# Shorter weight-splitting lead in the PEER query projection, with GpSimd taking more of the low parts, plus removal of the probe hooks

A Trainium2 kernel in raw Bass, reviewed for correctness before it was run.

## The reference

~~~python
import jax, jax.numpy as jnp
from jax import lax
import numpy as np
D_MODEL = 1024
BATCH = 1
SEQ = 512
DEPTH = 1
MEM_LEN = 256
EPS = 1e-6
GLA_HEADS = 4
GLA_DV = D_MODEL // (2 * GLA_HEADS)
GLA_DK = GLA_DV // 2
GLA_LOWRANK = 16
GLA_GATE_NORM = 16.0
GLA_CHUNK = 64
CONV_WIDTH = 4
SB_HEADS = 8
SB_DH = D_MODEL // (2 * SB_HEADS)
SB_BLOCK = 128
GLA_QK_W = GLA_HEADS * GLA_DK
GLA_V_W = GLA_HEADS * GLA_DV
SB_W = SB_HEADS * SB_DH
MIX_W = GLA_V_W + SB_W
CONV_W = 2 * GLA_QK_W + GLA_V_W
IN_COLS = CONV_W + GLA_V_W + GLA_LOWRANK + 3 * SB_W
X_HEADS = 4
X_DH = D_MODEL // X_HEADS
PEER_HEADS = 8
PEER_NKEYS = 128
PEER_N = PEER_NKEYS * PEER_NKEYS
PEER_DKEY = 256
PEER_TOPK = 16
PEER_TOKEN_BLOCK = 128
kernel_name = "hybrid_gla_stickbreak_peer_block"
def rms_norm(x, g):
    xf = x.astype(jnp.float32)
    y = xf * lax.rsqrt(jnp.mean(xf * xf, axis=-1, keepdims=True) + EPS)
    return (y * g.astype(jnp.float32)).astype(x.dtype)
def split_heads(a, n_heads):
    b, t, w = a.shape
    return a.reshape(b, t, n_heads, w // n_heads).transpose(0, 2, 1, 3)
def merge_heads(a):
    b, h, t, d = a.shape
    return a.transpose(0, 2, 1, 3).reshape(b, t, h * d)
def causal_short_conv(x, w):
    kw = w.shape[0]
    t = x.shape[1]
    xp = jnp.pad(x, ((0, 0), (kw - 1, 0), (0, 0)))
    y = sum(xp[:, k:k + t] * w[k] for k in range(kw))
    return jax.nn.silu(y)
def gla_chunked(q, k, v, log_decay):
    dtype = v.dtype
    b, h, t, dk = q.shape
    dv = v.shape[-1]
    c = GLA_CHUNK
    n = t // c
    def to_chunks(a):
        return a.astype(jnp.float32).reshape(b, h, n, c, a.shape[-1]).transpose(2, 0, 1, 3, 4)
    qc, kc, vc, gc = map(to_chunks, (q * dk ** -0.5, k, v, log_decay))
    causal = jnp.tril(jnp.ones((c, c), dtype=bool))
    def step(state, inp):
        qi, ki, vi, gi = inp
        cum = jnp.cumsum(gi, axis=2)
        cum_last = cum[:, :, -1, :]
        o_inter = jnp.einsum('bhcd,bhde->bhce', qi * jnp.exp(cum), state)
        diff = cum[:, :, :, None, :] - cum[:, :, None, :, :]
        decay = jnp.exp(jnp.where(causal[:, :, None], diff, -jnp.inf))
        scores = jnp.einsum('bhid,bhjd,bhijd->bhij', qi, ki, decay)
        o_intra = jnp.einsum('bhij,bhje->bhie', scores, vi)
        k_dec = ki * jnp.exp(cum_last[:, :, None, :] - cum)
        new_state = jnp.exp(cum_last)[..., None] * state + jnp.einsum('bhcd,bhce->bhde', k_dec, vi)
        return new_state, o_inter + o_intra
    s0 = jnp.zeros((b, h, dk, dv), jnp.float32)
    _, out = lax.scan(step, s0, (qc, kc, vc, gc))
    return out.transpose(1, 2, 0, 3, 4).reshape(b, h, t, dv).astype(dtype)
def stick_breaking_attention(q, k, v):
    b, h, t, d = q.shape
    scale = d ** -0.5
    outs = []
    for blk in range(t // SB_BLOCK):
        t0 = blk * SB_BLOCK
        t1 = t0 + SB_BLOCK
        qb, kb, vb = q[:, :, t0:t1], k[:, :, :t1], v[:, :, :t1]
        z = jnp.einsum('bhtd,bhsd->bhts', qb, kb).astype(jnp.float32) * scale
        strict = jnp.arange(t1)[None, :] < jnp.arange(t0, t1)[:, None]
        log_beta = jax.nn.log_sigmoid(z)
        log_one_minus = jnp.where(strict, jax.nn.log_sigmoid(-z), 0.0)
        tail = lax.cumsum(log_one_minus, axis=3, reverse=True) - log_one_minus
        weights = jnp.where(strict, jnp.exp(log_beta + tail), 0.0)
        outs.append(jnp.einsum('bhts,bhsd->bhtd', weights.astype(vb.dtype), vb))
    return jnp.concatenate(outs, axis=2)
def memory_cross_attention(hn, mn, w_q, w_kv, w_o):
    b, t, _ = hn.shape
    m = mn.shape[1]
    q = (hn @ w_q).reshape(b, t, X_HEADS, X_DH)
    k, v = jnp.split(mn @ w_kv, 2, axis=-1)
    k = k.reshape(b, m, X_HEADS, X_DH)
    v = v.reshape(b, m, X_HEADS, X_DH)
    s = jnp.einsum('bthd,bmhd->bhtm', q, k).astype(jnp.float32) * X_DH ** -0.5
    p = jax.nn.softmax(s, axis=-1).astype(v.dtype)
    o = jnp.einsum('bhtm,bmhd->bthd', p, v).reshape(b, t, X_HEADS * X_DH)
    return o @ w_o
def peer_ffn(xn, w_q, sub_keys, u, v):
    b, t, d = xn.shape
    q = (xn @ w_q).reshape(b, t, PEER_HEADS, 2, PEER_DKEY // 2)
    s = jnp.einsum('bthpk,hpnk->bthpn', q, sub_keys).astype(jnp.float32)
    top_s, top_i = lax.top_k(s, PEER_TOPK)
    cand_s = top_s[..., 0, :, None] + top_s[..., 1, None, :]
    cand_i = top_i[..., 0, :, None] * PEER_NKEYS + top_i[..., 1, None, :]
    cand_s = cand_s.reshape(b, t, PEER_HEADS, PEER_TOPK * PEER_TOPK)
    cand_i = cand_i.reshape(b, t, PEER_HEADS, PEER_TOPK * PEER_TOPK)
    best_s, best_pos = lax.top_k(cand_s, PEER_TOPK)
    expert_idx = jnp.take_along_axis(cand_i, best_pos, axis=-1)
    gates = jax.nn.softmax(best_s, axis=-1).astype(xn.dtype)
    hk = PEER_HEADS * PEER_TOPK
    n_blk = (b * t) // PEER_TOKEN_BLOCK
    xf = xn.reshape(n_blk, PEER_TOKEN_BLOCK, d)
    idx = expert_idx.reshape(n_blk, PEER_TOKEN_BLOCK, hk)
    gf = gates.reshape(n_blk, PEER_TOKEN_BLOCK, hk)
    def block(args):
        xb, ib, gb = args
        act = jax.nn.gelu(jnp.einsum('td,ted->te', xb, u[ib]))
        return jnp.einsum('te,ted->td', gb * act, v[ib])
    out = lax.map(block, (xf, idx, gf))
    return out.reshape(b, t, d)
def setup_inputs(seed: int = 0) -> dict:
    key = jax.random.key(seed)
    ks = jax.random.split(key, 21)
    f32 = jnp.float32
    def nrm(k, shape, scale):
        return jax.random.normal(k, shape, f32) * scale
    def gain(k, shape):
        return 1.0 + 0.02 * jax.random.normal(k, shape, f32)
    return {
        "x": nrm(ks[0], (BATCH, SEQ, D_MODEL), 1.0),
        "mem": nrm(ks[1], (BATCH, MEM_LEN, D_MODEL), 1.0),
        "mix_norm_g": gain(ks[2], (DEPTH, D_MODEL)),
        "w_in": nrm(ks[3], (DEPTH, D_MODEL, IN_COLS), D_MODEL ** -0.5),
        "gla_conv_w": nrm(ks[4], (DEPTH, CONV_WIDTH, CONV_W), CONV_WIDTH ** -0.5),
        "gla_gate_w": nrm(ks[5], (DEPTH, GLA_LOWRANK, GLA_QK_W), GLA_LOWRANK ** -0.5),
        "gla_gate_b": nrm(ks[6], (DEPTH, GLA_QK_W), 0.1),
        "gla_out_norm_g": gain(ks[7], (DEPTH, GLA_DV)),
        "sb_out_norm_g": gain(ks[8], (DEPTH, SB_W)),
        "w_out": nrm(ks[9], (DEPTH, MIX_W, D_MODEL), MIX_W ** -0.5),
        "xattn_norm_g": gain(ks[10], (DEPTH, D_MODEL)),
        "mem_norm_g": gain(ks[11], (DEPTH, D_MODEL)),
        "w_xq": nrm(ks[12], (DEPTH, D_MODEL, X_HEADS * X_DH), D_MODEL ** -0.5),
        "w_xkv": nrm(ks[13], (DEPTH, D_MODEL, 2 * X_HEADS * X_DH), D_MODEL ** -0.5),
        "w_xo": nrm(ks[14], (DEPTH, X_HEADS * X_DH, D_MODEL), (X_HEADS * X_DH) ** -0.5),
        "ffn_norm_g": gain(ks[15], (DEPTH, D_MODEL)),
        "peer_w_q": nrm(ks[16], (DEPTH, D_MODEL, PEER_HEADS * PEER_DKEY), D_MODEL ** -0.5),
        "peer_sub_keys": nrm(ks[17], (DEPTH, PEER_HEADS, 2, PEER_NKEYS, PEER_DKEY // 2), (PEER_DKEY // 2) ** -0.5),
        "peer_u": nrm(ks[18], (DEPTH, PEER_N, D_MODEL), D_MODEL ** -0.5),
        "peer_v": nrm(ks[19], (DEPTH, PEER_N, D_MODEL), PEER_HEADS ** -0.5),
        "final_norm_g": gain(ks[20], (D_MODEL,)),
    }
def reference(x, mem, mix_norm_g, w_in, gla_conv_w, gla_gate_w, gla_gate_b, gla_out_norm_g,
              sb_out_norm_g, w_out, xattn_norm_g, mem_norm_g, w_xq, w_xkv, w_xo, ffn_norm_g,
              peer_w_q, peer_sub_keys, peer_u, peer_v, final_norm_g):
    h = x
    c1 = CONV_W
    c2 = c1 + GLA_V_W
    c3 = c2 + GLA_LOWRANK
    c4 = c3 + SB_W
    c5 = c4 + SB_W
    for l in range(DEPTH):
        xn = rms_norm(h, mix_norm_g[l])
        proj = xn @ w_in[l]
        gla_qkv, gla_og, gla_low, sb_q, sb_k, sb_v = jnp.split(proj, [c1, c2, c3, c4, c5], axis=-1)
        gla_qkv = causal_short_conv(gla_qkv, gla_conv_w[l])
        g_q, g_k, g_v = jnp.split(gla_qkv, [GLA_QK_W, 2 * GLA_QK_W], axis=-1)
        log_decay = jax.nn.log_sigmoid((gla_low @ gla_gate_w[l] + gla_gate_b[l]).astype(jnp.float32)) / GLA_GATE_NORM
        o_gla = gla_chunked(split_heads(g_q, GLA_HEADS), split_heads(g_k, GLA_HEADS),
                            split_heads(g_v, GLA_HEADS), split_heads(log_decay, GLA_HEADS))
        o_gla = merge_heads(rms_norm(o_gla, gla_out_norm_g[l])) * jax.nn.silu(gla_og)
        o_sb = stick_breaking_attention(split_heads(sb_q, SB_HEADS), split_heads(sb_k, SB_HEADS),
                                        split_heads(sb_v, SB_HEADS))
        o_sb = rms_norm(merge_heads(o_sb), sb_out_norm_g[l])
        h = h + jnp.concatenate([o_gla, o_sb], axis=-1) @ w_out[l]
        h = h + memory_cross_attention(rms_norm(h, xattn_norm_g[l]), rms_norm(mem, mem_norm_g[l]),
                                       w_xq[l], w_xkv[l], w_xo[l])
        h = h + peer_ffn(rms_norm(h, ffn_norm_g[l]), peer_w_q[l], peer_sub_keys[l], peer_u[l], peer_v[l])
    return rms_norm(h, final_norm_g)
_drawn_inputs = setup_inputs
def setup_inputs(seed=0):
    import zlib
    import numpy as np
    out = dict(_drawn_inputs(seed))
    spreads = {}
    factors = {'gla_gate_b': 4.031,
     'gla_out_norm_g': 4.199,
     'sb_out_norm_g': 3.213,
     'xattn_norm_g': 8.0,
     'mem_norm_g': 7.178,
     'ffn_norm_g': 21.274,
     'final_norm_g': 8.721}
    for name, (base, spread) in spreads.items():
        noise = np.random.default_rng([zlib.crc32(name.encode()), seed]).standard_normal(out[name].shape)
        drawn = base * np.exp(spread * noise) if base else spread * noise
        out[name] = __import__('jax').numpy.asarray(drawn.astype(out[name].dtype))
    for name, factor in factors.items():
        out[name] = (out[name] * factor).astype(out[name].dtype)
    return out
~~~

## The kernel before

This version passed the check below.

Parts that the change does not touch are left out, as marked.

~~~python
from contextlib import ExitStack
import numpy as np
import concourse.bass as bass
from concourse import mybir
F32 = mybir.dt.float32
F32R = mybir.dt.float32r
U32 = mybir.dt.uint32
ALU = mybir.AluOpType
ACT = mybir.ActivationFunctionType
AX = mybir.AxisListType
P = 128
D = 1024
DC = D // P
T = 512
TB = T // P
M = 256
MB = M // P
EPS = 1e-6
GH, GDK, GDV, LOWRANK = 4, 64, 128, 16
GATE_NORM = 16.0
CONV = 4
CONV_BLOCKS = (2 * GH * GDK + GH * GDV) // P
SH, SD = 8, 64
XH, XD = 4, 256
PH, NKEYS, TOPK = 8, 128, 16
HP = 2 * PH
SLOTS = PH * TOPK
HALF = T // 2
NEG = -3.0e38
LEVELS = [64, 32, 16, 8, 4, 2, 1]
Q_CONV, Q_OG, Q_SBQ, Q_SBK, Q_SBV, Q_OUT, Q_XK, Q_XV, Q_XQ, Q_XO, Q_PQ = 0, 2, 3, 4, 5, 6, 8, 10, 12, 14, 16
NQUADS = 20
NTILES = 4 * NQUADS
RAW, SPLIT = 4, 8
V_MIX, V_XA, V_MEM, V_FFN, V_CONV, V_GATEB, V_GLAG, V_SBG = 0, 8, 16, 24, 32, 64, 66, 67
NVEC = 71
C_ID, C_ONES, C_TRI, C_IOTA16 = 0, 128, 256, 384
NCONST = 400
SOFF = [0, 512, 896, 1152]
SLEN = [512, 384, 256, 128]
STOT = 1280
# ... lines 42 to 47 left out
class Groups:
# ... lines 49 to 57 left out
            else:
                counts.dve += 1
                self.value.append(counts.dve)
            self.who.append(who)
        counts.full += len(plan)
    def bank(self, name):
        return self.at[name] % self.banks
    def full(self, name):
        return self.base + self.at[name] + 1
    def read(self, name):
        n = self.at[name]
        return self.who[n], self.value[n]
    def before(self, name):
        n = self.at[name] - self.banks
        return None if n < 0 else (self.who[n], self.value[n])
def layer(nc, A, out, stop_after=None, probe=None):
    top = ExitStack()
    def sem(name):
        return top.enter_context(nc.semaphore(name))
    def sb(stack, name, shape, dt=F32):
        return stack.enter_context(nc.sbuf_tensor(name, shape, dt))
    psum_full = sem("psum_full")
    act_evac = sem("act_evac")
    dve_evac = sem("dve_evac")
    evac = {"act": act_evac, "dve": dve_evac}
    act_chain, dve_chain, pool_chain = sem("act_chain"), sem("dve_chain"), sem("pool_chain")
    tile_loaded = [sem(f"tile_loaded{s}") for s in range(RAW)]
    w_hi_done, w_split = sem("w_tile_hi"), sem("w_tile_split")
    small_loaded = sem("small_loaded")
    stored = sem("stored")
    C = Counts()
    loads = [0]
    steps = {"act": 0, "dve": 0, "pool": 0}
    chains = {"act": act_chain, "dve": dve_chain, "pool": pool_chain}
    def link(eng, who, ins):
        steps[who] += 1
        ins.then_inc(chains[who], 1)
        eng.wait_ge(chains[who], steps[who])
    psum = [top.enter_context(nc.psum_tensor(f"bank{b}", [P, 512], F32)) for b in range(8)]
    iota_t = sb(top, "iota", [P, P])
    slot_t = sb(top, "slot_t", [P, 3, T])
    main = ExitStack()
    const = sb(main, "const", [P, NCONST])
    vec = sb(main, "vec", [P, NVEC])
    act_t = sb(main, "act_t", [P, DC, T])
    ident = const[:, C_ID:C_ID + P]
    ones = const[:, C_ONES:C_ONES + P]
# ... lines 105 to 107 left out
    h_scratch = nc.dram_tensor("h_scratch", [P, TB, D], F32, kind="Internal").ap()
    xf_scratch = nc.dram_tensor("xf_scratch", [P, 2, DC, HALF], F32, kind="Internal").ap()
# ... lines 110 to 112 left out
    def load_tile(sp, n):
        if n >= NTILES:
            return
        if n >= RAW:
            sp.wait_ge(w_split, n - RAW + 1)
        sp.dma_start(w_raw[:, n % RAW], A["w_tiles"][:, n]).then_inc(tile_loaded[n % RAW], 16)
    def load_tiles(sp, a, b):
        for n in range(a, b):
            load_tile(sp, n + RAW)
    def tile_hi(act, w, n, first):
        act.wait_ge(tile_loaded[n % RAW], 16 * (n // RAW + 1))
        if n - SPLIT >= first:
            act.wait_ge(psum_full, tile_last[n - SPLIT])
        nc.scalar.activation(w[0][:, n % SPLIT], w_raw[:, n % RAW], ACT.Identity).then_inc(w_hi_done, 1)
    def tile_lo(queue, w, n, engine=nc.vector):
        queue.wait_ge(w_hi_done, n + 1)
        engine.tensor_tensor(w[1][:, n % SPLIT], w_raw[:, n % RAW], w[0][:, n % SPLIT].bitcast(F32),
                                ALU.subtract).then_inc(w_split, 1)
    def pair(stack, name, shape):
        return sb(stack, name + "_hi", shape, F32R), sb(stack, name + "_lo", shape, F32R)
    def opened(pe, g, name):
        old = g.before(name)
# ... lines 135 to 139 left out
        eng.wait_ge(evac[who], value)
    x_block = [sem(f"x_block{t}") for t in range(TB)]
    ssq = sb(main, "ssq", [P, TB])
    with nc.Block() as block:
        @block.sync
        def _(sp):
            for t in range(TB):
                sp.dma_start(h[:, t], A["x"][:, t]).then_inc(x_block[t], 16)
            sp.dma_start(const[:], A["const"]).then_inc(small_loaded, 16)
            sp.dma_start(iota_t[:], A["iota"]).then_inc(small_loaded, 16)
            sp.dma_start(vec[:], A["vec"]).then_inc(small_loaded, 16)
            for n in range(RAW):
                load_tile(sp, n)
            sp.wait_ge(small_loaded, 48)
    loads[0] = 48
    def rsqrt_mean(dve, stack, name, var, n):
        pass
    def norm_transpose(name, src, nt, width, gain_at, dst, chunk0=0, parts=None, summed=None, loaded=None):
        nc_chunks = width // P
        stack = ExitStack()
        sq = sb(stack, name + "_sq", [P, width])
        stat = sb(stack, name + "_stat", [P, 5, nt])
        xs = sb(stack, name + "_xs", [P, nt, width])
        total = stat[:, 0, :] if summed is None else summed
        a_sum, a_sqrt, d_scaled = sem(name + "_sum"), sem(name + "_sqrt"), sem(name + "_scaled")
        a_hi, d_lo = sem(name + "_hi_done"), sem(name + "_lo_done")
        plan = [((t, c), "dve") for t in range(nt) for c in range(0, nc_chunks, 4)]
        g = Groups(C, plan)
        sums = nt if summed is None else 0
        with nc.Block() as block:
            @block.scalar
            def _(act):
                if summed is None:
                    for t in range(nt):
                        if loaded:
# ... lines 175 to 187 left out
            def _(dve):
# ... lines 189 to 198 left out
                def scale(t):
                    nc.vector.tensor_scalar(xs[:, t, :], src[:, t, :], stat[:, 4, t:t + 1], None,
                                            ALU.mult).then_inc(d_scaled, 1)
                def low_part(t):
# ... lines 203 to 222 left out
            def _(pe):
                for t in range(nt):
                    pe.wait_ge(d_scaled, t + 1)
                    for c in range(0, nc_chunks, 4):
# ... lines 227 to 230 left out
                        last.then_inc(psum_full, 1)
        stack.close()
    def three(bank, lhs, rhs, start, stop):
        nc.tensor.matmul(bank, lhs(1), rhs(0), start=start, stop=False)
        nc.tensor.matmul(bank, lhs(0), rhs(1), start=False, stop=False)
        return nc.tensor.matmul(bank, lhs(0), rhs(0), start=False, stop=stop)
    def projected(pe, g, name, w, tile, x, n):
        bank = opened(pe, g, name)
        pe.wait_ge(w_split, tile + 1)
        for c in range(DC):
            last = three(bank[:, 0:n], lambda s: w[s][:, tile % SPLIT, c, :], lambda s: x[s][:, c, :], c == 0, c == DC - 1)
        last.then_inc(psum_full, 1)
    def projected_natural(pe, g, name, w, q, x, t):
        bank = opened(pe, g, name)
        pe.wait_ge(w_split, 4 * q + 4)
        e = 4 * q % SPLIT
        for c in range(DC):
# ... lines 248 to 278 left out
    with nc.Block() as block:
# ... lines 280 to 285 left out
        def _(pe):
            pe.wait_ge(small_loaded, loads[0] + 32)
            bank = opened(pe, g, "low")
            for c in range(DC):
                last = nc.tensor.matmul(bank[0:LOWRANK, :], w_low[:, c, :], act_t[:, c, :],
                                        start=(c == 0), stop=(c == DC - 1))
            last.then_inc(psum_full, 1)
# ... lines 293 to 301 left out
            for t in range(TB):
                projected_natural(pe, g, ("og", t), w, Q_OG, x2, t)
            for q, name in ((Q_SBQ, "sq"), (Q_SBK, "sk")):
                for n in range(4):
# ... lines 306 to 309 left out
        def _(dve):
            for n in range(SPLIT):
                tile_lo(dve, w, n)
            for n in range(CONV_BLOCKS):
# ... lines 314 to 317 left out
                dve.wait_ge(psum_full, g.full(("conv", n)))
                link(dve, "dve", nc.vector.tensor_scalar(y, x[:], tap(CONV - 1), None, ALU.mult))
                for back in range(1, CONV - 1):
                    link(dve, "dve", nc.vector.scalar_tensor_tensor(
# ... lines 322 to 324 left out
                nc.vector.scalar_tensor_tensor(out=y[:, back:], in0=x[:, 0:T - back], scalar=tap(0), in1=y[:, back:],
                                               op0=ALU.mult, op1=ALU.add).then_inc(dve_evac, 1)
                tile_lo(dve, w, n + SPLIT)
            for n in range(4 * Q_SBK, 4 * Q_OUT):
                tile_lo(dve, w, n)
            for n in range(4):
                dve.wait_ge(psum_full, g.full(("sk", n)))
                nc.vector.tensor_copy(s_k[:, n, :], psum[g.bank(("sk", n))][:]).then_inc(dve_evac, 1)
            for t in range(TB):
                dve.wait_ge(psum_full, g.full(("sv", t)))
                nc.vector.tensor_copy(s_v[:, t, :], psum[g.bank(("sv", t))][:]).then_inc(dve_evac, 1)
        @block.scalar
        def _(act):
            for n in range(SPLIT):
                tile_hi(act, w, n, 0)
            act.wait_ge(psum_full, g.full("low"))
            nc.scalar.activation(low[:], psum[g.bank("low")][0:LOWRANK, :], ACT.Identity).then_inc(act_evac, 1)
            for n in range(CONV_BLOCKS):
                if n == 4:
                    for m in range(2):
                        act.wait_ge(psum_full, g.full(f"gate{m}"))
                        nc.scalar.activation(zg[:, m, :], psum[g.bank(f"gate{m}")][:], ACT.Identity,
                                             bias=vec[:, V_GATEB + m:V_GATEB + m + 1]).then_inc(act_evac, 1)
                wait_read(act, g, ("conv", n))
                nc.scalar.activation(qkv[:, n, :], conv[:, n % 2, :], ACT.Silu).then_inc(conv_silu, 1)
                tile_hi(act, w, n + SPLIT, 0)
            for t in range(TB):
                act.wait_ge(psum_full, g.full(("og", t)))
                nc.scalar.activation(og[:, t, :], psum[g.bank(("og", t))][:], ACT.Silu).then_inc(act_evac, 1)
            for n in range(4 * Q_SBK, 4 * Q_SBV):
                tile_hi(act, w, n, 0)
            for n in range(4):
                act.wait_ge(psum_full, g.full(("sq", n)))
                nc.scalar.activation(s_q[:, n, :], psum[g.bank(("sq", n))][:], ACT.Identity,
                                     scale=float(SD) ** -0.5).then_inc(act_evac, 1)
                tile_hi(act, w, 4 * Q_SBV + n, 0)
    loads[0] += 32
    stage.close()
    if probe:
        probe("proj", dict(qkv=qkv, zg=zg, og=og, s_q=s_q, s_k=s_k, s_v=s_v))
    stage = ExitStack()
    masks = sb(stage, "masks", [P, len(LEVELS) + 1, P], U32)
    cum = sb(stage, "cum", [P, 2, TB, P])
    lv_e = sb(stage, "lv_e", [P, 2, 2 * T])
    lv_q = sb(stage, "lv_q", [P, 2, 2, T])
    lv_k = sb(stage, "lv_k", [P, 2, 2, T])
    q_s = sb(stage, "q_s", [P, 2, T])
    q_in = sb(stage, "q_in", [P, 2, T])
    k_dec = sb(stage, "k_dec", [P, 2, T])
    k_nat = sb(stage, "k_nat", [P, 2, TB, P])
    dec = sb(stage, "dec", [P, 2, TB])
    v_nat = sb(stage, "v_nat", [P, TB, GH * GDV])
    scores = sb(stage, "scores", [P, GH, TB, P])
    state = sb(stage, "state", [P, 2, 2, GDV])
    o_gla = sb(stage, "o_gla", [P, TB, GH * GDV])
    gst = sb(stage, "gst", [P, 5, TB * GH])
    tmp = lv_e[:].rearrange("p a b -> p (a b)")
    NL = len(LEVELS)
    names = ["gl_mask", "gl_abs", "gl_ln", "gl_cum", "gl_diff", "gl_exp", "gl_fac", "gl_qin", "gl_kdiff",
             "gl_kexp", "gl_kdec", "gl_sq", "gl_var", "gl_sqrt", "gl_on", "gl_clear", "gl_qs", "gl_decay", "gl_scored"]
    S = {n: sem(n) for n in names}
# ... lines 386 to 395 left out
    with nc.Block() as block:
# ... lines 397 to 400 left out
        def _(act):
            z = zg[:].rearrange("p a b -> p (a b)")
            z2 = lv_q[:, 0].rearrange("p a b -> p (a b)")
            link(act, "act", nc.scalar.activation(z2, z, ACT.Abs))
# ... lines 405 to 436 left out
            for x in range(GH):
                act.wait_ge(psum_full, g.full(("gt", x)))
                nc.scalar.activation(act_t[:, x, :], psum[g.bank(("gt", x))][:], ACT.Identity,
                                     scale=vec[:, V_GLAG:V_GLAG + 1]).then_inc(act_evac, 1)
        @block.vector
        def _(dve):
            link(dve, "dve", nc.vector.memset(lv_k[:], 0.0))
            nc.vector.memset(lv_q[:, 1], 0.0)
            nc.vector.memset(scores[:], 0.0).then_inc(S["gl_clear"], 1)
            nc.vector.tensor_scalar(q_s[:], qkv[:, 0:2, :], float(GDK) ** -0.5, None, ALU.mult).then_inc(S["gl_qs"], 1)
            dve.wait_ge(S["gl_ln"], 1)
            zf = zg[:].rearrange("p a b -> p (a b)")
            z2 = lv_q[:, 0].rearrange("p a b -> p (a b)")
            link(dve, "dve", nc.vector.scalar_tensor_tensor(out=zf, in0=zf, scalar=0.0, in1=z2,
# ... lines 451 to 539 left out
            link(dve, "dve", nc.vector.tensor_tensor(of, of, gst[:, 4, :].unsqueeze(2).to_broadcast([P, TB * GH, GDV]),
                                                     ALU.mult))
            nc.vector.tensor_tensor(o_gla[:], o_gla[:], og[:], ALU.mult).then_inc(S["gl_on"], 1)
        @block.tensor
        def _(pe):
            for x in range(GH):
                bank = opened(pe, g, ("vt", x))
                for t in range(TB):
                    last = nc.tensor.transpose(bank[:, t * P:(t + 1) * P], qkv[:, 4 + x, t * P:(t + 1) * P], ident)
                last.then_inc(psum_full, 1)
            def level(l, q, k):
# ... lines 551 to 557 left out
            pe.wait_ge(S["gl_qs"], 1)
            level(0, q_s, qkv[:, 2:4, :])
            pe.wait_ge(S["gl_kdec"], 1)
            for x in range(2):
# ... lines 562 to 586 left out
                    last.then_inc(psum_full, 1)
                if t < TB - 1:
                    bank = opened(pe, g, ("st", t))
                    for x in range(2):
                        last = nc.tensor.matmul(bank[:, 2 * x * GDV:2 * (x + 1) * GDV], k_nat[:, x, t, :],
                                                v_nat[:, t, 2 * x * GDV:2 * (x + 1) * GDV], start=True, stop=True)
                    last.then_inc(psum_full, 1)
            pe.wait_ge(S["gl_on"], 1)
            for x in range(GH):
                bank = opened(pe, g, ("gt", x))
                for t in range(TB):
                    last = nc.tensor.transpose(bank[:, t * P:(t + 1) * P], o_gla[:, t, x * GDV:(x + 1) * GDV], ident)
                last.then_inc(psum_full, 1)
    loads[0] += 16
    stage.close()
    if probe:
        probe("gla", dict(act_t=act_t))
    stage = ExitStack()
    ZR, PR, WR, LC, LP = 4, 3, 2, 2, 3
    zb = sb(stage, "zb", [P, ZR, STOT])
    sp_ = sb(stage, "sp", [P, PR, STOT])
    wb = sb(stage, "wb", [P, WR, STOT])
    o_sb = sb(stage, "o_sb", [P, TB, SH * SD])
    s_names = ["sb_ln", "sb_sp", "sb_spm", "sb_arg", "sb_w", "sb_wm"]
    S = {n: sem(n) for n in s_names}
    plan = []
    for i in range(SH + LP):
        if i < SH:
            plan += [(("z", i, s), "dve") for s in range(TB)]
        if LC <= i < SH + LC:
            plan += [(("c", i - LC, s), "dve") for s in range(TB)]
        if i >= LP:
            plan += [(("pv", i - LP), "act")]
    g = Groups(C, plan)
    with nc.Block() as block:
        @block.tensor
        def _(pe):
            for i in range(SH + LP):
                if i < SH:
                    x, r = i // 2, slice(SD * (i % 2), SD * (i % 2) + SD)
                    for s in range(TB):
                        bank = opened(pe, g, ("z", i, s))
                        nc.tensor.matmul(bank[:, 0:SLEN[s]], s_k[r, x, s * P:(s + 1) * P], s_q[r, x, s * P:T],
                                         start=True, stop=True).then_inc(psum_full, 1)
                if LC <= i < SH + LC:
# ... lines 632 to 640 left out
                if i >= LP:
# ... lines 642 to 644 left out
                    for t in range(TB):
                        for s in range(t + 1):
                            at = SOFF[s] + (t - s) * P
                            last = nc.tensor.matmul(bank[:, t * SD:(t + 1) * SD], wb[:, n % WR, at:at + P],
                                                    s_v[:, s, n * SD:(n + 1) * SD], start=(s == 0), stop=(s == t))
                    last.then_inc(psum_full, 1)
        @block.scalar
# ... lines 652 to 696 left out
        @block.gpsimd
        def _(pool):
            def strict(buf, done):
                for s in range(TB):
                    piece = buf[:, SOFF[s]:SOFF[s] + P]
                    last = nc.gpsimd.affine_select(out=piece, in_=piece, compare_op=ALU.is_gt, fill=0.0, base=0,
                                                   pattern=[[1, P]], channel_multiplier=-1)
                last.then_inc(done, 1)
            for i in range(SH + LC):
                if i >= LC:
                    pool.wait_ge(S["sb_w"], i - LC + 1)
                    strict(wb[:, (i - LC) % WR, :], S["sb_wm"])
                if i < SH:
                    pool.wait_ge(S["sb_sp"], i + 1)
                    strict(sp_[:, i % PR, :], S["sb_spm"])
    norm_transpose("nsb", o_sb, TB, SH * SD, V_SBG, act_t, GH * GDV // P)
    stage.close()
    mixer.close()
    if probe:
        probe("sb", dict(act_t=act_t))
    def add_projection(name, q0):
        stage = ExitStack()
        x = pair(stage, name + "_x", [P, DC, T])
        w = pair(stage, name + "_w", [P, SPLIT, DC, P])
        x_hi_done, x_split = sem(name + "_x_hi"), sem(name + "_x_split")
        squares, squared = sb(stage, name + "_sq", [P, D]), sem(name + "_squared")
        g = Groups(C, [((t, half), "dve") for t in range(TB) for half in range(2)])
        for n in range(8):
            tile_last[4 * q0 + n] = g.full((TB - 1, n // 4))
        with nc.Block() as block:
            @block.sync
            def _(sp):
                load_tiles(sp, 4 * q0, 4 * q0 + 8)
            @block.tensor
            def _(pe):
# ... lines 732 to 736 left out
            def _(act):
                for t in range(TB):
                    cols = slice(t * P, (t + 1) * P)
                    nc.scalar.activation(x[0][:, :, cols], act_t[:, :, cols], ACT.Identity).then_inc(x_hi_done, 1)
                    if t < 2:
                        for n in range(4 * t, 4 * t + 4):
                            tile_hi(act, w, 4 * q0 + n, 4 * q0)
                for t in range(TB):
                    wait_read(act, g, (t, 1))
# ... lines 746 to 749 left out
            def _(dve):
                for t in range(TB):
                    cols = slice(t * P, (t + 1) * P)
                    dve.wait_ge(x_hi_done, t + 1)
                    nc.vector.tensor_tensor(x[1][:, :, cols], act_t[:, :, cols], x[0][:, :, cols].bitcast(F32),
                                            ALU.subtract).then_inc(x_split, 1)
                    if t < 2:
                        for n in range(4 * t, 4 * t + 4):
                            tile_lo(dve, w, 4 * q0 + n)
                for t in range(TB):
                    for half in range(2):
                        dve.wait_ge(psum_full, g.full((t, half)))
                        o = h[:, t, 512 * half:512 * half + 512]
                        nc.vector.tensor_tensor(o, o, psum[g.bank((t, half))][:], ALU.add).then_inc(dve_evac, 1)
        stage.close()
    add_projection("wout", Q_OUT)
    if probe:
        probe("h1", dict(h=h))
    xa = ExitStack()
    xk = sb(xa, "xk", [P, DC, M])
    xv = sb(xa, "xv", [P, MB, D])
    xq = sb(xa, "xq", [P, DC, T])
    stage = ExitStack()
    mem = sb(stage, "mem", [P, MB, D])
    mem_t = sb(stage, "mem_t", [P, DC, M])
    m2 = pair(stage, "mem", [P, DC, M])
    w = pair(stage, "w_xkv", [P, SPLIT, DC, P])
    with nc.Block() as block:
        @block.sync
        def _(sp):
            sp.dma_start(mem[:], A["mem"]).then_inc(small_loaded, 16)
            sp.wait_ge(small_loaded, loads[0] + 16)
    loads[0] += 16
# ... lines 783 to 789 left out
    with nc.Block() as block:
# ... lines 791 to 801 left out
        def _(act):
            for n in range(4 * Q_XK, 4 * Q_XQ):
                tile_hi(act, w, n, 4 * Q_XK)
        @block.vector
        def _(dve):
            for n in range(SPLIT):
                tile_lo(dve, w, 4 * Q_XK + n)
            for n in range(DC):
# ... lines 810 to 819 left out
    x2 = pair(stage, "xh", [P, DC, T])
    norm_transpose("nxa", h, TB, D, V_XA, act_t, parts=x2, summed=ssq[:])
    w = pair(stage, "w_xq", [P, SPLIT, DC, P])
    g = Groups(C, [(n, "act") for n in range(DC)])
    for n in range(8):
        tile_last[4 * Q_XQ + n] = g.full(n)
    with nc.Block() as block:
# ... lines 827 to 838 left out
        def _(act):
            for n in range(4 * Q_XQ, 4 * Q_XO):
                tile_hi(act, w, n, 4 * Q_XQ)
            for n in range(DC):
                act.wait_ge(psum_full, g.full(n))
# ... lines 844 to 850 left out
    XSCALE = float(XD) ** -0.5
# ... lines 852 to 859 left out
    with nc.Block() as block:
# ... lines 861 to 910 left out
        def _(dve):
            for i in range(XH + 1):
                if i < XH:
# ... lines 914 to 918 left out
                    link(dve, "dve", ins)
                    nc.vector.tensor_scalar(xst[:, i, 1, :], xst[:, i, 0, :], -XSCALE, None, ALU.mult).then_inc(x_max, 1)
                    wait_read(dve, g, ("s", i, 1))
                    link(dve, "dve", nc.vector.reciprocal(xst[:, i, 3, :], xst[:, i, 2, :]))
                    nc.vector.tensor_tensor(prob[:, i % 2], prob[:, i % 2],
                                            xst[:, i, 3, :].unsqueeze(2).to_broadcast([P, TB, M]),
                                            ALU.mult).then_inc(x_norm, 1)
                if i >= 1:
                    for c in range(2):
                        dve.wait_ge(psum_full, g.full(("o", i - 1, c)))
                        nc.vector.tensor_copy(act_t[:, 2 * (i - 1) + c, :],
                                              psum[g.bank(("o", i - 1, c))][:]).then_inc(dve_evac, 1)
    stage.close()
    xa.close()
    add_projection("xo", Q_XO)
    if probe:
        probe("h2", dict(h=h))
    stage = ExitStack()
    x2 = pair(stage, "xf", [P, DC, T])
    norm_transpose("nffn", h, TB, D, V_FFN, act_t, parts=x2, summed=ssq[:])
    w = pair(stage, "w_pq", [P, SPLIT, DC, P])
    ROWS, RW = 10, 8
    NC = ROWS * RW
    HS = TB * TOPK
    keys = sb(stage, "keys", [P, HP, NKEYS])
    pq = sb(stage, "pq", [P, 2, T])
    ps = sb(stage, "ps", [P, 4, TB, NKEYS])
    pw = sb(stage, "pw", [P, 2, TB, NKEYS])
    top_v = sb(stage, "top_v", [P, 4, TB, TOPK])
    top_i = sb(stage, "top_i", [P, 4, TB, TOPK], U32)
    cand = sb(stage, "cand", [P, TB, NC])
    cw = sb(stage, "cw", [P, TB, NC])
    best = sb(stage, "best", [P, TB, TOPK])
    pos = sb(stage, "pos", [P, TB, TOPK], U32)
    posx = sb(stage, "posx", [P, 2, HS], U32)
    posf = sb(stage, "posf", [P, 2, HS])
    extra = sb(stage, "extra", [P, 3, HS])
    rank = sb(stage, "rank", [P, 2, HS])
# ... lines 957 to 961 left out
    plan = []
    for i in range(HP + 1):
        if i < HP:
            plan += [(("q", i), "act")]
        if i >= 1:
            plan += [(("s", i - 1), "act")]
    plan += [(("t", t), "act") for t in range(TB)]
    g = Groups(C, plan)
    for n in range(HP):
        tile_last[4 * Q_PQ + n] = g.full(("q", n))
    with nc.Block() as block:
        @block.sync
        def _(sp):
            load_tiles(sp, 4 * Q_PQ, 4 * Q_PQ + SPLIT)
            sp.dma_start(keys[:], A["keys"]).then_inc(small_loaded, 16)
            load_tiles(sp, 4 * Q_PQ + SPLIT, 4 * Q_PQ + 2 * SPLIT)
            sp.dma_start(h_scratch, h[:]).then_inc(stored, 16)
            for half in range(2):
                sp.dma_start(xf_scratch[:, half], act_t[:, :, half * HALF:(half + 1) * HALF]).then_inc(stored, 16)
            load_tiles(sp, 4 * Q_PQ + 2 * SPLIT, NTILES)
            sp.wait_ge(stored, 48)
        @block.tensor
        def _(pe):
            for i in range(HP + 1):
                if i < HP:
                    projected(pe, g, ("q", i), w, 4 * Q_PQ + i, x2, T)
                if i >= 1:
                    if i == 1:
                        pe.wait_ge(small_loaded, loads[0] + 16)
                    wait_read(pe, g, ("q", i - 1))
                    bank = opened(pe, g, ("s", i - 1))
                    for t in range(TB):
                        last = nc.tensor.matmul(bank[:, t * P:(t + 1) * P], pq[:, (i - 1) % 2, t * P:(t + 1) * P],
                                                keys[:, i - 1, :], start=True, stop=True)
                    last.then_inc(psum_full, 1)
            pe.wait_ge(r_triple, 1)
            for t in range(TB):
                bank = opened(pe, g, ("t", t))
                for s in range(3):
                    last = nc.tensor.transpose(bank[:, s * P:(s + 1) * P], triple[:, t, s, :], ident)
                last.then_inc(psum_full, 1)
        @block.gpsimd
        def _(pool):
            pool.wait_ge(w_split, 4 * Q_PQ + SPLIT)
            for n in range(SPLIT, HP):
                tile_lo(pool, w, 4 * Q_PQ + n, nc.gpsimd)
        @block.scalar
        def _(act):
            for n in range(SPLIT):
                tile_hi(act, w, 4 * Q_PQ + n, 4 * Q_PQ)
            for i in range(HP + 1):
                if i < HP:
                    act.wait_ge(psum_full, g.full(("q", i)))
                    if i >= 2:
                        act.wait_ge(psum_full, g.full(("s", i - 2)))
                    nc.scalar.activation(pq[:, i % 2, :], psum[g.bank(("q", i))][:], ACT.Identity).then_inc(act_evac, 1)
                    if i + SPLIT < HP:
                        tile_hi(act, w, 4 * Q_PQ + i + SPLIT, 4 * Q_PQ)
                if i >= 1:
                    act.wait_ge(psum_full, g.full(("s", i - 1)))
                    if i >= 5:
                        act.wait_ge(r_top, i - 4)
                    nc.scalar.activation(ps[:, (i - 1) % 4], psum[g.bank(("s", i - 1))][:].rearrange(
                        "p (t n) -> p t n", t=TB), ACT.Identity).then_inc(act_evac, 1)
            act.wait_ge(r_diff, PH)
            nc.scalar.activation(triple[:, :, 2, :], triple[:, :, 2, :], ACT.Exp).then_inc(r_exp, 1)
            for t in range(TB):
                act.wait_ge(psum_full, g.full(("t", t)))
                nc.scalar.activation(slot_t[:, :, t * P:(t + 1) * P],
                                     psum[g.bank(("t", t))][:, 0:3 * P].rearrange("p (s t) -> p s t", s=3),
                                     ACT.Identity).then_inc(act_evac, 1)
        @block.vector
        def _(dve):
            def lockstep(*chains):
                chains = list(chains)
                while chains:
                    last = None
                    for chain in list(chains):
                        ins = next(chain, None)
                        if ins is None:
                            chains.remove(chain)
                        else:
                            last = ins
                    if last is not None:
                        link(dve, "dve", last)
            def one_after_another(*chains):
# ... lines 1048 to 1066 left out
            def combine(x):
# ... lines 1068 to 1091 left out
                pf = pos[:].rearrange("p t k -> p (t k)")
                nc.vector.tensor_scalar(posx[:, 0, :], pf, 3, None, ALU.logical_shift_right)
                yield nc.vector.tensor_scalar(posx[:, 1, :], pf, RW - 1, None, ALU.bitwise_and)
                yield nc.vector.tensor_copy(posf[:], posx[:])
                row, col = posf[:, 0, :], posf[:, 1, :]
                end, shift, moved = extra[:, 0, :], extra[:, 1, :], extra[:, 2, :]
                a, b = rank[:, 0, :], rank[:, 1, :]
                nc.vector.tensor_scalar(end, row, float(ROWS - 1), None, ALU.is_equal)
                nc.vector.tensor_scalar(shift, row, 1.0, float(RW), ALU.is_equal, ALU.mult)
                yield nc.vector.tensor_scalar(a, row, -1.0, 0.0, ALU.add, ALU.max)
                yield nc.vector.tensor_tensor(moved, end, col, ALU.mult)
                nc.vector.tensor_tensor(a, a, moved, ALU.add)
                yield nc.vector.tensor_tensor(b, col, moved, ALU.subtract)
                yield nc.vector.tensor_tensor(b, b, shift, ALU.add)
                yield nc.vector.tensor_tensor(
                    picked[:], rank[:].unsqueeze(3).to_broadcast([P, 2, HS, TOPK]),
                    iota16.unsqueeze(1).unsqueeze(1).to_broadcast([P, 2, HS, TOPK]), ALU.is_equal)
                pick = picked[:].rearrange("p s (t k) a -> p (s t) k a", k=TOPK)
                yield nc.vector.tensor_tensor(
                    pick, pick, idxf[:].rearrange("p s t a -> p (s t) a").unsqueeze(2).to_broadcast(
                        [P, 2 * TB, TOPK, TOPK]), ALU.mult)
                for s in range(2):
                    ins = nc.vector.reduce_sum(triple[:, :, s, x * TOPK:(x + 1) * TOPK],
                                               picked[:, s].rearrange("p (t k) a -> p t k a", k=TOPK), axis=AX.X)
                yield ins
            for n in range(SPLIT):
                tile_lo(dve, w, 4 * Q_PQ + n)
            lockstep(one_after_another(top(0), top(1)))
            for x in range(1, PH):
                lockstep(combine(x - 1), one_after_another(top(2 * x), top(2 * x + 1)))
            lockstep(combine(PH - 1))
            dve.wait_ge(r_exp, 1)
            gate = triple[:, :, 2, :].rearrange("p t (x k) -> p t x k", k=TOPK)
            gs4 = lambda n: gs[:, n, :].rearrange("p (t x) -> p t x", x=PH)
            link(dve, "dve", nc.vector.reduce_sum(gs4(0), gate, axis=AX.X))
            link(dve, "dve", nc.vector.reciprocal(gs[:, 1, :], gs[:, 0, :]))
            nc.vector.tensor_tensor(gate, gate, gs4(1).unsqueeze(3).to_broadcast([P, TB, PH, TOPK]),
                                    ALU.mult).then_inc(r_triple, 1)
    loads[0] += 16
    stage.close()
    main.close()
    if probe:
        probe("slot", dict(slot_t=slot_t))
    peer = ExitStack()
    NB = 4
    NT, HOT = 8, 4
    G = sb(peer, "gates", [P, NKEYS, HALF])
    raw = sb(peer, "raw", [P, 4, D])
    xs_hi = sb(peer, "xs_hi", [P, DC, HALF], F32R)
    xs_lo = sb(peer, "xs_lo", [P, DC, HALF], F32R)
    u_hi = sb(peer, "u_hi", [P, 2, DC, P], F32R)
    u_lo = sb(peer, "u_lo", [P, 2, DC, P], F32R)
    v_hi = sb(peer, "v_hi", [P, 2, D], F32R)
    v_lo = sb(peer, "v_lo", [P, 2, D], F32R)
    u_loaded = [sem(f"u_loaded{k}") for k in range(2)]
    v_loaded = [sem(f"v_loaded{k}") for k in range(2)]
    hot_ready, hot_used, g_read = sem("hot_ready"), sem("hot_used"), sem("g_read")
    u_hi_done, u_lo_done, v_hi_done, v_lo_done = (sem(x) for x in ("u_hi_done", "u_lo_done", "v_hi_done", "v_lo_done"))
# ... lines 1150 to 1153 left out
    BODIES = NKEYS // NB
    TBODIES = HALF // NT
    for half in range(2):
# ... lines 1157 to 1160 left out
        with nc.Block() as block:
# ... lines 1162 to 1165 left out
            def _(dve):
                def body(i, first):
                    for k in range(NT):
                        if not (first and k < HOT):
                            dve.wait_ge(hot_used, i * NT + (half * HALF + k + 1 - HOT))
                        col = lambda s: slot_t[:, s, bass.ds(i * NT + (t0 + k), 1)]
                        nc.vector.tensor_scalar(hot[:, k % HOT, 0, :], iota, col(0), None, ALU.is_equal)
                        nc.vector.tensor_scalar(hot[:, k % HOT, 1, :], iota, col(1), col(2), ALU.is_equal,
                                                ALU.mult).then_inc(hot_ready, 1)
# ... lines 1175 to 1428 left out
def kernel(**inputs):
# ... lines 1430 to 1433 left out
    A = {k: nc.dram_tensor("in_" + k, v.shape, mybir.dt.from_np(v.dtype), kind="ExternalInput").ap()
         for k, v in arrays.items()}
    out = nc.dram_tensor("out_0", [P, TB, D], F32, kind="ExternalOutput").ap()
# ... lines 1437 to 1440 left out
~~~

## The change

The PEER query stage splits each of its 16 weight tiles into a high part on ScalarE and a low part on VectorE or GpSimd. The change introduces `AHEAD = 4`, so only four tiles are split before the projection loop and each later tile is split four trips ahead of its use. VectorE then does four low parts instead of eight and can start the top-k work sooner, while GpSimd does the other twelve. The unused `probe` and `stop_after` arguments and the empty `rsqrt_mean` are removed.

~~~diff
--- before.py
+++ after.py
@@ -69,9 +69,9 @@
         return self.who[n], self.value[n]
     def before(self, name):
         n = self.at[name] - self.banks
         return None if n < 0 else (self.who[n], self.value[n])
-def layer(nc, A, out, stop_after=None, probe=None):
+def layer(nc, A, out):
     top = ExitStack()
     def sem(name):
         return top.enter_context(nc.semaphore(name))
     def sb(stack, name, shape, dt=F32):
@@ -151,10 +151,8 @@
             for n in range(RAW):
                 load_tile(sp, n)
             sp.wait_ge(small_loaded, 48)
     loads[0] = 48
-    def rsqrt_mean(dve, stack, name, var, n):
-        pass
     def norm_transpose(name, src, nt, width, gain_at, dst, chunk0=0, parts=None, summed=None, loaded=None):
         nc_chunks = width // P
         stack = ExitStack()
         sq = sb(stack, name + "_sq", [P, width])
@@ -359,10 +357,8 @@
                                      scale=float(SD) ** -0.5).then_inc(act_evac, 1)
                 tile_hi(act, w, 4 * Q_SBV + n, 0)
     loads[0] += 32
     stage.close()
-    if probe:
-        probe("proj", dict(qkv=qkv, zg=zg, og=og, s_q=s_q, s_k=s_k, s_v=s_v))
     stage = ExitStack()
     masks = sb(stage, "masks", [P, len(LEVELS) + 1, P], U32)
     cum = sb(stage, "cum", [P, 2, TB, P])
     lv_e = sb(stage, "lv_e", [P, 2, 2 * T])
@@ -598,10 +594,8 @@
                     last = nc.tensor.transpose(bank[:, t * P:(t + 1) * P], o_gla[:, t, x * GDV:(x + 1) * GDV], ident)
                 last.then_inc(psum_full, 1)
     loads[0] += 16
     stage.close()
-    if probe:
-        probe("gla", dict(act_t=act_t))
     stage = ExitStack()
     ZR, PR, WR, LC, LP = 4, 3, 2, 2, 3
     zb = sb(stage, "zb", [P, ZR, STOT])
     sp_ = sb(stage, "sp", [P, PR, STOT])
@@ -711,10 +705,8 @@
                     strict(sp_[:, i % PR, :], S["sb_spm"])
     norm_transpose("nsb", o_sb, TB, SH * SD, V_SBG, act_t, GH * GDV // P)
     stage.close()
     mixer.close()
-    if probe:
-        probe("sb", dict(act_t=act_t))
     def add_projection(name, q0):
         stage = ExitStack()
         x = pair(stage, name + "_x", [P, DC, T])
         w = pair(stage, name + "_w", [P, SPLIT, DC, P])
@@ -762,10 +754,8 @@
                         o = h[:, t, 512 * half:512 * half + 512]
                         nc.vector.tensor_tensor(o, o, psum[g.bank((t, half))][:], ALU.add).then_inc(dve_evac, 1)
         stage.close()
     add_projection("wout", Q_OUT)
-    if probe:
-        probe("h1", dict(h=h))
     xa = ExitStack()
     xk = sb(xa, "xk", [P, DC, M])
     xv = sb(xa, "xv", [P, MB, D])
     xq = sb(xa, "xq", [P, DC, T])
@@ -930,15 +920,14 @@
                                               psum[g.bank(("o", i - 1, c))][:]).then_inc(dve_evac, 1)
     stage.close()
     xa.close()
     add_projection("xo", Q_XO)
-    if probe:
-        probe("h2", dict(h=h))
     stage = ExitStack()
     x2 = pair(stage, "xf", [P, DC, T])
     norm_transpose("nffn", h, TB, D, V_FFN, act_t, parts=x2, summed=ssq[:])
     w = pair(stage, "w_pq", [P, SPLIT, DC, P])
     ROWS, RW = 10, 8
+    AHEAD = 4
     NC = ROWS * RW
     HS = TB * TOPK
     keys = sb(stage, "keys", [P, HP, NKEYS])
     pq = sb(stage, "pq", [P, 2, T])
@@ -1001,23 +990,23 @@
                     last = nc.tensor.transpose(bank[:, s * P:(s + 1) * P], triple[:, t, s, :], ident)
                 last.then_inc(psum_full, 1)
         @block.gpsimd
         def _(pool):
-            pool.wait_ge(w_split, 4 * Q_PQ + SPLIT)
-            for n in range(SPLIT, HP):
+            pool.wait_ge(w_split, 4 * Q_PQ + AHEAD)
+            for n in range(AHEAD, HP):
                 tile_lo(pool, w, 4 * Q_PQ + n, nc.gpsimd)
         @block.scalar
         def _(act):
-            for n in range(SPLIT):
+            for n in range(AHEAD):
                 tile_hi(act, w, 4 * Q_PQ + n, 4 * Q_PQ)
             for i in range(HP + 1):
                 if i < HP:
                     act.wait_ge(psum_full, g.full(("q", i)))
                     if i >= 2:
                         act.wait_ge(psum_full, g.full(("s", i - 2)))
                     nc.scalar.activation(pq[:, i % 2, :], psum[g.bank(("q", i))][:], ACT.Identity).then_inc(act_evac, 1)
-                    if i + SPLIT < HP:
-                        tile_hi(act, w, 4 * Q_PQ + i + SPLIT, 4 * Q_PQ)
+                    if i + AHEAD < HP:
+                        tile_hi(act, w, 4 * Q_PQ + i + AHEAD, 4 * Q_PQ)
                 if i >= 1:
                     act.wait_ge(psum_full, g.full(("s", i - 1)))
                     if i >= 5:
                         act.wait_ge(r_top, i - 4)
@@ -1113,9 +1102,9 @@
                 for s in range(2):
                     ins = nc.vector.reduce_sum(triple[:, :, s, x * TOPK:(x + 1) * TOPK],
                                                picked[:, s].rearrange("p (t k) a -> p t k a", k=TOPK), axis=AX.X)
                 yield ins
-            for n in range(SPLIT):
+            for n in range(AHEAD):
                 tile_lo(dve, w, 4 * Q_PQ + n)
             lockstep(one_after_another(top(0), top(1)))
             for x in range(1, PH):
                 lockstep(combine(x - 1), one_after_another(top(2 * x), top(2 * x + 1)))
@@ -1129,10 +1118,8 @@
                                     ALU.mult).then_inc(r_triple, 1)
     loads[0] += 16
     stage.close()
     main.close()
-    if probe:
-        probe("slot", dict(slot_t=slot_t))
     peer = ExitStack()
     NB = 4
     NT, HOT = 8, 4
     G = sb(peer, "gates", [P, NKEYS, HALF])
~~~

## The check

The check is the build for the chip, then a run in the instruction-level simulator with its race detector on. The run must end, and the outputs must be finite and agree with the reference within bounds. The ways it can end:

A. it passes
B. a data race: two accesses to the same memory (SBUF, PSUM or DRAM) that nothing orders, a PSUM bank conflict among them
C. a semaphore race: a wait that different increments can meet, or an increment or clear that is not ordered with a wait and can change what the wait sees
D. deadlock or hang: instructions wait on each other for ever, whether the build finds the cycle, the simulator stops, or the run times out
E. NaN or inf turns up in an output or on the way
F. wrong values: finite, but they differ from the reference by more than the check allows
G. a read of memory that was never written or still holds another tile's data, or an access out of bounds
H. the build refuses the kernel: no space, an operand or instruction that the hardware rules do not allow, or a check of the builder such as low-precision accumulation
I. the chip stops the program with an error

## The review, before the run

The probe hooks and `rsqrt_mean` have no effect on the normal path, so removing them is safe. The real change is `AHEAD` in the query stage. Call the tiles local 0..15, which are global 64..79, since `4 * Q_PQ` is 64.

**Checked and found safe**
- Increments of `w_split`: VectorE raises it from 64 to 68. GpSimd first runs `pool.wait_ge(w_split, 4 * Q_PQ + AHEAD)`, which is 68, then raises it to 80. The two writers are ordered and the total is unchanged.
- `w_hi_done`: ScalarE alone increments it. It does locals 0..3 up front and local i+4 on trip i for i = 0..11, so 16 in all and in order.
- Reuse of the eight hi/lo slots: local n overwrites n-8. `tile_hi` still waits for `tile_last[n - SPLIT]`, and a lead of four makes that wait easier to meet.
- Reuse of `w_raw`: `sp.wait_ge(w_split, n - RAW + 1)` orders each refill after the low part that reads the slot.
- `pq`, `ps` and the PSUM plan: untouched.
- Shapes, dtypes, space and arithmetic: unchanged. GpSimd still reads and writes SBUF only.

**The sync queue against the new lead**

The sync block issues in this order:

`load_tiles(sp, 4 * Q_PQ, 4 * Q_PQ + SPLIT)`
`sp.dma_start(keys[:], A["keys"]).then_inc(small_loaded, 16)`

`load_tiles` loads n + RAW, so the first line loads tiles 68..75. Tile n waits for `w_split >= n - 3`: tile 72 needs 69, 73 needs 70, 74 needs 71 and 75 needs 72. The `keys` DMA sits behind all of these in the same queue, so it is issued only after `w_split` has reached 72. That means the low parts of locals 0..7 are done.

Before the change, ScalarE and VectorE split locals 0..7 ahead of any dependence on the projection loop. `w_split` reached 72 without TensorE's help.

After the change, locals 4..7 are split inside the ScalarE loop:

1. Locals 0..3 are split and `w_split` is 68. TensorE runs q0.
2. ScalarE trip 0 evacuates q0 and runs `tile_hi` for local 4. GpSimd makes `w_split` 69, and tile 72 is loaded.
3. TensorE trip 1 runs q1, then reaches `pe.wait_ge(small_loaded, loads[0] + 16)`. This is the wait for `keys`.
4. ScalarE trip 1 evacuates q1 and runs `tile_hi` for local 5. GpSimd makes `w_split` 70, and tile 73 is loaded.
5. ScalarE trip 1 then reaches `act.wait_ge(psum_full, g.full(("s", i - 1)))`, which is s0. TensorE produces s0 only after the `keys` wait.
6. Sync waits for `w_split >= 71` before loading tile 74. That needs the low part of local 6, whose high part ScalarE makes on trip 2.

The cycle is closed. TensorE waits for `keys`, `keys` waits behind tile 74 in the sync queue, and tile 74 waits for the low part of local 6. GpSimd waits for the high part of local 6, ScalarE waits for s0, and s0 waits for TensorE. `w_split` stops at 70.

VectorE stalls as well, because the top-k work needs the scores evacuated into `ps`.

Could `small_loaded` already hold the value? `loads[0]` counts every earlier small load, and this stage adds exactly 16 for `keys`. If the wait could be met early, the previous version would have raced on `keys`, and it passed. No other sync instruction issues `keys`, and the diff does not move the load.

The Trainium skill's page "Debugging Trainium Hangs" lists an unsatisfiable set of semaphore waits as a cause of kernel hangs, and this is one. It does not depend on timing. No race comes earlier in the stage, since the waits checked above order the accesses up to that point.

The place that deserves the least trust is the position of the `keys` DMA behind `load_tiles(sp, 4 * Q_PQ, 4 * Q_PQ + SPLIT)`, which still assumes eight tiles split up front.

Chances: A 2%, B 1%, C 1%, D 94%, E 0.5%, F 0.5%, G 0.5%, H 0.5%, I 0%.

Forecast: D

## The result

The version deadlocked.

~~~text
DeadlockException: Deadlock detected!
simulate(): machine quiescent with 28 timeline(s) still parked — deadlock:
  core 0 I-4294: parked on SemWait { wait: SyncWait { sync_type: semaphore, id: 111, ant_name: Some("w_tile_split"), wait_mode: sem_ge_imm, wait_value: Some(71), wait_reg: None }, receive_overhead_ns: 0 }
  core 0 I-4363: parked on SemWait { wait: SyncWait { sync_type: semaphore, id: 112, ant_name: Some("small_loaded"), wait_mode: sem_ge_imm, wait_value: Some(128), wait_reg: None }, receive_overhead_ns: 12 }
  core 0 I-4842: parked on SemWait { wait: SyncWait { sync_type: semaphore, id: 110, ant_name: Some("w_tile_hi"), wait_mode: sem_ge_imm, wait_value: Some(71), wait_reg: None }, receive_overhead_ns: 35 }
  core 0 I-4844: parked on DeviceAcquire { device: Engine { engine: Pool, component: WAIT_STAGE }, role: OTHER, parts: DeviceParts { mask: 65535, mode: 0 } }
  core 0 I-4846: parked on DeviceAcquire { device: Engine { engine: Pool, component: WAIT_STAGE }, role: OTHER, parts: DeviceParts { mask: 65535, mode: 0 } }
  core 0 I-4848: parked on DeviceAcquire { device: Engine { engine: Pool, component: WAIT_STAGE }, role: OTHER, parts: DeviceParts { mask: 65535, mode: 0 } }
  core 0 I-4850: parked on DeviceAcquire { device: Engine { engine: Pool, component: WAIT_STAGE }, role: OTHER, parts: DeviceParts { mask: 65535, mode: 0 } }
  core 0 I-4852: parked on DeviceAcquire { device: Engine { engine: Pool, component: WAIT_STAGE }, role: OTHER, parts: DeviceParts { mask: 65535, mode: 0 } }
  core 0 I-4854: parked on DeviceAcquire { device: Engine { engine: Pool, component: WAIT_STAGE }, role: OTHER, parts: DeviceParts { mask: 65535, mode: 0 } }
  core 0 I-4856: parked on DeviceAcquire { device: Engine { engine: Pool, component: WAIT_STAGE }, role: OTHER, parts: DeviceParts { mask: 65535, mode: 0 } }
  core 0 I-4858: parked on DeviceAcquire { device: Engine { engine: Pool, component: WAIT_STAGE }, role: OTHER, parts: DeviceParts { mask: 65535, mode: 0 } }
  core 0 I-4880: parked on SemWait { wait: SyncWait { sync_type: semaphore, id: 100, ant_name: Some("psum_full"), wait_mode: sem_ge_imm, wait_value: Some(247), wait_reg: None }, receive_overhead_ns: 8 }
  core 0 I-4882: parked on DeviceAcquire { device: Engine { engine: Activation, component: WAIT_STAGE }, role: OTHER, parts: DeviceParts { mask: 65535, mode: 0 } }
  core 0 I-5014: parked on SemWait { wait: SyncWait { sync_type: semaphore, id: 101, ant_name: Some("act_evac"), wait_mode: sem_ge_imm, wait_value: Some(64), wait_reg: None }, receive_overhead_ns: 7 }
[cut]
~~~

## The repair

A later version passed the same check. Against the failing version:

~~~diff
--- before.py
+++ after.py
@@ -955,21 +955,20 @@
         if i >= 1:
             plan += [(("s", i - 1), "act")]
     plan += [(("t", t), "act") for t in range(TB)]
     g = Groups(C, plan)
     for n in range(HP):
         tile_last[4 * Q_PQ + n] = g.full(("q", n))
     with nc.Block() as block:
         @block.sync
         def _(sp):
-            load_tiles(sp, 4 * Q_PQ, 4 * Q_PQ + SPLIT)
             sp.dma_start(keys[:], A["keys"]).then_inc(small_loaded, 16)
-            load_tiles(sp, 4 * Q_PQ + SPLIT, 4 * Q_PQ + 2 * SPLIT)
+            load_tiles(sp, 4 * Q_PQ, 4 * Q_PQ + 2 * SPLIT)
             sp.dma_start(h_scratch, h[:]).then_inc(stored, 16)
             for half in range(2):
                 sp.dma_start(xf_scratch[:, half], act_t[:, :, half * HALF:(half + 1) * HALF]).then_inc(stored, 16)
             load_tiles(sp, 4 * Q_PQ + 2 * SPLIT, NTILES)
             sp.wait_ge(stored, 48)
         @block.tensor
         def _(pe):
             for i in range(HP + 1):
                 if i < HP:
~~~

## Why

**Cause.** The change lowers the lead to four tiles but leaves the sync block's order as it was:

`load_tiles(sp, 4 * Q_PQ, 4 * Q_PQ + SPLIT)`
`sp.dma_start(keys[:], A["keys"]).then_inc(small_loaded, 16)`

`4 * Q_PQ` is 64, and `load_tiles` loads `n + RAW`, so the first line loads tiles 68 to 75. `load_tile` first waits for `w_split >= n - RAW + 1`, which is 65 for tile 68 and 72 for tile 75. The `keys` load can therefore be issued only after `w_split` has reached 72.

**Where each engine stops, in its own code order.**

- TensorE: the trip `i == 1` has q1, then `pe.wait_ge(small_loaded, loads[0] + 16)`, then s0. The shown increments of `loads[0]` are 48 + 32 + 16 + 16 = 112, so the wait is for 128. The tool shows `small_loaded` with 128.
- ScalarE: four high parts come first. Trip 0 adds tile 68 and trip 1 adds tile 69, so `w_hi_done` is 70. Trip 1 then waits for s0, and the high part of tile 70 comes only in trip 2. The `psum_full` wait at 247 fits s0, because s0 is the first group that TensorE cannot finish.
- GpSimd: tile 70 needs `w_hi_done` at 71. The tool shows `w_tile_hi` with 71, with eight later Pool entries queued behind it. `w_split` is 64 + 4 + 2 = 70.
- Sync: tile 74 needs `w_split` at 71, and `keys` stands after tiles 74 and 75. The tool shows `w_tile_split` with 71.

TensorE waits for `keys`, which sync holds behind tile 74. Sync waits for the low part of tile 70, which GpSimd holds. GpSimd waits for ScalarE's trip 2, and ScalarE waits for s0, which stands after TensorE's `keys` wait. The cycle is closed.

Before the change, the eight tiles split ahead of the loop took `w_split` to exactly 72, so `keys` went out without any help from TensorE.

**The repair.** It moves the `keys` `dma_start` to the front of the block, where no `w_split` wait precedes it. `small_loaded` reaches 128 and TensorE produces s0. ScalarE then enters trip 2, the low part of tile 70 follows and tile 74 can be loaded. This removes an edge of the cycle, so it is a cure. No wait is dropped or loosened, and `AHEAD = 4` stays.

Merging the two `load_tiles` calls into one range keeps the tiles and their order. By itself it does nothing for the fault.

In the failing change, removing the `probe` hooks, `stop_after` and `rsqrt_mean` plays no part. In GpSimd and VectorE, `AHEAD` only moves work between the two engines. The move that closes the cycle is in ScalarE, where the high parts of tiles 68 to 71 go inside the loop that needs s0.

By count, `AHEAD = 6` with the old order would also let `w_split` reach 72 without s0. This was not run.

**Not settled.** The base of the `psum_full` count depends on lines left out, so 247 is tied to s0 by position and not by a full count. The `act_evac` wait at 64 is probably VectorE's top-k work, since the other four engines have their own parked semaphore waits, but its lines are left out. The parked list is cut.

## On a chip

It should hang on a chip too: the cycle consists of semaphore waits in four in-order programs and does not depend on timing. This rests on the code and on the Trainium skill's page "Debugging Trainium Hangs", which names an unsatisfiable set of semaphore waits as a cause of kernel hangs; no chip run is shown.

## The review in hindsight

The forecast was right, and so was the mechanism. The deciding step was to read the sync queue in issue order: "The `keys` DMA sits behind all of these in the same queue, so it is issued only after `w_split` has reached 72." The review then counted `w_split` under the new lead and found that it "stops at 70".

The tool's values agree: sync waits for 71, GpSimd waits for `w_tile_hi` at 71, and TensorE waits on `small_loaded`. The review's remark that VectorE would stall on the scores is compatible with the parked `act_evac` wait, whose lines are left out.

The review listed increment totals and the reuse of `w_raw` as safe, and both statements hold. The `w_raw` wait is nonetheless an edge of the cycle, which shows that a wait can be correct as ordering and still take part in a deadlock. No real flaw shows.

## What to carry to other kernels

When a prefetch lead is shortened, find every load that stands behind throttled loads in the same issuing queue, and compute the semaphore value that each of those needs. Then check that this value can be reached without any work that follows, directly or through other engines, a wait for the load behind them. Totals that still match do not show this; the count must be taken at the point where each engine first blocks. A load with no dependence on the throttle may be moved ahead of it, as the repair did; check that its destination is free that early.
